# A change to a kernel

A Trainium2 kernel in raw Bass. Each change is traced through the code before it is run; then its result is given, and at the end why.

## The inputs

From the reference program:

~~~python
D_MODEL = 1024
BATCH = 1
SEQ = 1024
DEPTH = 1
DEC_BATCH = 1
DEC_SEQ = 64
PAST_LEN = 512
CHUNK = 64
D_A = 512
D_B = 512
CONV_A = 31
CONV_B = 3
D_FF = 2816
CONV_F = 3
D_IN = 2 * D_A + 3 * D_B + 2 * D_MODEL
RMS_EPS = 1e-6
LN_EPS = 1e-5
kernel_name = "gated_parallel_conv_streaming_encoder"
_drawn_inputs = setup_inputs
def setup_inputs(seed: int = 0) -> dict:
    key = jax.random.key(seed)
    ks = jax.random.split(key, 24)
    f32 = jnp.float32
    nrm = lambda k, shape, s: jax.random.normal(k, shape, f32) * s
    return {
        "x_prompt": nrm(ks[0], (BATCH, SEQ, D_MODEL), 1.0),
        "x_sample": nrm(ks[1], (DEC_BATCH, DEC_SEQ, D_MODEL), 1.0),
        "cache_conv_a": nrm(ks[2], (DEPTH, DEC_BATCH, CONV_A - 1, D_A), 0.5),
        "cache_conv_b": nrm(ks[3], (DEPTH, DEC_BATCH, CONV_B - 1, D_B), 0.5),
        "cache_ffn_conv": nrm(ks[4], (DEPTH, DEC_BATCH, CONV_F - 1, D_FF), 0.5),
        "norm1_g": 1.0 + nrm(ks[5], (DEPTH, D_MODEL), 0.02),
        "w_in": nrm(ks[6], (DEPTH, D_MODEL, D_IN), D_MODEL ** -0.5),
        "b_gate": nrm(ks[7], (DEPTH, 2 * D_MODEL), 0.02),
        "dw_a": nrm(ks[8], (DEPTH, CONV_A, D_A), CONV_A ** -0.5),
        "b_dw_a": nrm(ks[9], (DEPTH, D_A), 0.02),
        "ln_a_g": 1.0 + nrm(ks[10], (DEPTH, D_A), 0.02),
        "ln_a_b": nrm(ks[11], (DEPTH, D_A), 0.02),
        "w_a_out": nrm(ks[12], (DEPTH, D_A, D_MODEL), D_A ** -0.5),
        "dw_b": nrm(ks[13], (DEPTH, CONV_B, D_B), CONV_B ** -0.5),
        "w_b_out": nrm(ks[14], (DEPTH, D_B, D_MODEL), D_B ** -0.5),
        "w_o": nrm(ks[15], (DEPTH, D_MODEL, D_MODEL), D_MODEL ** -0.5),
        "norm2_g": 1.0 + nrm(ks[16], (DEPTH, D_MODEL), 0.02),
        "w_up": nrm(ks[17], (DEPTH, D_MODEL, 2 * D_FF), D_MODEL ** -0.5),
        "dw_f": nrm(ks[18], (DEPTH, CONV_F, D_FF), CONV_F ** -0.5),
        "w_down": nrm(ks[19], (DEPTH, D_FF, D_MODEL), D_FF ** -0.5),
        "final_g": 1.0 + nrm(ks[20], (D_MODEL,), 0.02),
    }
def setup_inputs(seed=0):
    import zlib
    import numpy as np
    out = dict(_drawn_inputs(seed))
    spreads = {}
    factors = {'b_gate': 8.0,
     'b_dw_a': 4.783,
     'ln_a_g': 7.39,
     'ln_a_b': 8.0,
     'norm2_g': 2.858,
     'final_g': 8.677,
     'cache_conv_b': 3.299}
    for name, (base, spread) in spreads.items():
        noise = np.random.default_rng([zlib.crc32(name.encode()), seed]).standard_normal(out[name].shape)
        drawn = base * np.exp(spread * noise) if base else spread * noise
        out[name] = __import__('jax').numpy.asarray(drawn.astype(out[name].dtype))
    for name, factor in factors.items():
        out[name] = (out[name] * factor).astype(out[name].dtype)
    return out
~~~

## The kernel

This version passes the check below. Parts that the changes do not touch are left out, as marked.

~~~python
from contextlib import ExitStack
import concourse.bass as bass
from concourse import mybir
F32 = mybir.dt.float32
F32R = mybir.dt.float32r
ALU = mybir.AluOpType
ACT = mybir.ActivationFunctionType
P = 128
CHUNKS = 3
def streaming_encoder(nc: bass.Bass, ins, outs):
    D = ins["x_prompt"].shape[2]
    NP = ins["x_prompt"].shape[1]
    NS = ins["x_sample"].shape[1]
    TAPS_A, DA = ins["dw_a"].shape[1:]
    TAPS_B, DB = ins["dw_b"].shape[1:]
    TAPS_F, DF = ins["dw_f"].shape[1:]
    RMS_EPS, LN_EPS = 1e-6, 1e-5
    KD, KA, KB, KF = D // P, DA // P, DB // P, DF // P
    HA, H = TAPS_A - 1, TAPS_B - 1
    assert TAPS_F == TAPS_B == 3 and KA == KB == 4 and KD == 8 and KF % 2 == 0
    P0 = 2 * H
    S0 = P0 + NP
    W = S0 + NS
    CW = W // CHUNKS
    assert CW * CHUNKS == W and CW % 2 == 0 and CW <= 512
    UW = 2 * HA + NP + NS
    CVW = UW - HA
    US = 2 * HA + NP
    CS = HA + NP
    TILES = [(0, r, P, P0 + r) for r in range(0, NP, P)] + [(1, 0, NS, S0)]
    NT = len(TILES)
    SW = NT * P
    T3 = NT // CHUNKS
    CUTS = [P0] + [P0 + T3 * P * c for c in range(1, CHUNKS)] + [W]
# ... lines 35 to 40 left out
    N_WO = N_P2 + 2 * KD
    N_F = N_WO + KD
    G = KF // 2
    X_A, Y_A = 0, NT // 2
    X_B, Y_B = X_A + KA, Y_A + KA
    X_P1, Y_P1 = X_B + 3 * KB // 2, Y_B + 3 * KB // 2
    X_P2, Y_P2 = X_P1 + KD, Y_P1 + KD
# ... lines 48 to 54 stand in the diff
    S_LNR = S_VAR + 1
    S_XT = S_LNR + 2
    S_STATE = S_XT + NT
    S_MS = S_STATE + 1
# ... lines 59 to 64 stand in the diff
        [("dw_a", TAPS_A * KA), ("b_dw_a", KA)],
        [("cache_conv_a", HA * KA), ("cache_conv_b", H * KB)],
# ... lines 67 to 71 left out
        pack_rows.append(sum(r for _, r in pack))
        assert pack_rows[-1] <= P and n % 2 == 0
        for name, rows in pack:
# ... lines 75 to 79 left out
    def place(name, shape, dtype, offset=None):
        size = 4
        for s in shape[1:]:
            size *= s
        if offset is None:
            offset = at[0]
            at[0] += -(-size // 64) * 64
            assert at[0] <= nc.sbuf_usable_end
# ... lines 88 to 120 stand in the diff
    EB = EA + CVW
    EC = EB + SW
# ... lines 123 to 126 left out
    stream = res[:, :].rearrange("p (c n) -> p c n", c=KD)
    x_slot = [xr[:, s * D:(s + 1) * D] for s in range(3)]
# ... lines 129 to 135 stand in the diff
    ST_B = 2 * HA * KA
    ST_F = ST_B + 2 * H * KB
    def every(ap, first, count, step, k):
        return ap[:, first:first + count * step].rearrange("p (r c) -> p r c", c=step)[:, :, bass.ds(k, 1)]
# ... lines 140 to 148 stand in the diff
        x_in = [sem(f"x_in{s}") for s in range(3)]
        xr_in = [sem(f"xr_in{s}") for s in range(2)]
        params_in, g1_in, gf_in = sem("params_in"), sem("g1_in"), sem("gf_in")
        w_in = [sem("w_in0"), sem("w_in1")]
        wd_in = sem("wd_in")
        stored = sem("stored")
# ... lines 155 to 161 stand in the diff
        warm = sem("warm")
        ss_done, sq_done, silu_done, state_done = sem("ss_done"), sem("sq_done"), sem("silu_done"), sem("state_done")
        xhat_done, hist_done, u_part, tap_done = sem("xhat_done"), sem("hist_done"), sem("u_part"), sem("tap_done")
        b_step, ln_step, prod_done, stat_step = sem("b_step"), sem("ln_step"), sem("prod_done"), sem("stat_step")
        f_step, y_done = sem("f_step"), sem("y_done")
        wo_part, added_part = sem("wo_part"), sem("added_part")
        value_part, ac_part, qhi_part, qlo_part = sem("value_part"), sem("ac_part"), sem("qhi_part"), sem("qlo_part")
        last_added = sem("last_added")
        def last_wo(c):
            return (wo_part, c + 1) if c < CHUNKS - 1 else (unit_done, N_F)
        def last_wo_added(c):
            return (added_part, c + 1) if c < CHUNKS - 1 else (y_out, Y_F0)
        LAST_BANKS = 4
        TURN_BEFORE = [(1, 1), (1, 3), (1, 7), (2, 1), (2, 4), (2, 6)]
        NORM_AFTER = [(1, 4), (1, 6), (2, 2), (2, 4)]
        def rows3(ap):
            return ap.rearrange("p (c n) -> p c n", c=CHUNKS)
        def bank(b):
            return b[:, :, 0:CW]
# ... lines 181 to 186 left out
        def output_banks(t):
            b, first_bank = OUT_BANKS[t]
            return b[0:TILES[t][2], first_bank:first_bank + 2, :].rearrange("p b n -> p (b n)")
# ... lines 190 to 193 left out
        w_up_cols = ins["w_up"].rearrange("l (k p) c -> p (l k) c", p=P)
# ... lines 195 to 203 left out
        def _(sp):
# ... lines 205 to 210 left out
            def load(src, c, n0, per=0, i=0, first=False):
                s, k = n0 % 2, src.shape[1]
                if not first:
                    n = n0 + per * i
                    sp.wait_ge(wlo_done, n - 1)
                sp.dma_start(w_raw[:, s, 0:k * P].rearrange("p (k c) -> p k c", k=k),
                             src[:, :, bass.ds(c, P)]).then_inc(w_in[s], 16)
# ... lines 218 to 226 left out
            for k, pack in enumerate(PACKS):
                r = 0
                for name, rows in pack:
                    src = ins[name]
                    dims = " ".join("abcd"[:len(src.shape) - 1])
                    src = src.rearrange(f"{dims} (k p) -> ({dims} k) p", p=P)
# ... lines 233 to 242 left out
            for n0, gate, proj in ((N_P1, GB, w_b_cols), (N_P2, GA, w_a_cols)):
                with sp.Fori(1, KD // 2 + 1) as i:
                    load(w_in_cols, gate - 2 * P + 2 * P * i, n0 - 4, 4, i)
                    load(w_in_cols, gate - P + 2 * P * i, n0 - 3, 4, i)
                    load(proj, 2 * P * i - 2 * P, n0 - 2, 4, i)
                    load(proj, 2 * P * i - P, n0 - 1, 4, i)
# ... lines 249 to 263 stand in the diff
            for s, group in enumerate(("p", "s")):
                sp.dma_start(outs[f"new_conv_a_{group}"].rearrange("l b r (c p) -> (l b r c) p", p=P),
# ... lines 266 to 277 left out
        def _(pool):
# ... lines 279 to 302 left out
            pool.wait_ge(qlo_done, KB + 2 * KA)
            pool.memset(stream[:, :, 0:P0], 0.0).then_inc(pads_done, 1)
            pool.wait_ge(s_full, S_XT + NT - SKIP)
# ... lines 306 to 311 stand in the diff
                                   ALU.mult, ALU.add).then_inc(mean_done, 1)
# ... lines 313 to 316 left out
        def _(pe):
            def products(dst, w_at, a, cols, k, first, last):
                hi, lo = a
# ... lines 320 to 330 stand in the diff
                start = cols[0] - (c * CW if cuts is None else cuts[c])
# ... lines 332 to 348 stand in the diff
                    if c < len(hooks) and hooks[c]:
                        hooks[c]()
            def turn_params():
                pe.wait_ge(params_in, 16 * sum(len(p) for p in PACKS))
                pe.wait_ge(s_out, S_COLS)
                for k, rows in enumerate(pack_rows):
                    last = pe.transpose(S[:, 0, pack_at[k]:pack_at[k] + rows], packs[0:rows, k, :],
                                        ident[0:rows, 0:rows])
                last.then_inc(s_full, 1)
            def turn_input(t):
                rows = TILES[t][2]
                pe.wait_ge(xhat_done, t + 1)
                b, first_bank, free = (Y, 1, y_out) if t % 2 else (S, 0, s_out)
                if t >= 2:
                    pe.wait_ge(free, t // 2)
                for k in range(KD):
                    last = pe.transpose(b[:, first_bank + k // 4, (k % 4) * P:(k % 4) * P + rows],
# ... lines 366 to 376 left out
                def before(k):
                    if k == 0:
                        turned(need[c])
                    for t in turns.get((n, c, k), ()):
                        turn_input(t)
# ... lines 382 to 480 left out
            def ffn_in(c):
                return lambda k: pe.wait_ge(hlo_done, KD + KD * c + k + 1)
            def rms_columns():
# ... lines 484 to 486 left out
            def rms_row(part):
                def run():
                    if part == 0:
                        pe.wait_ge(stat_step, KD + 2)
# ... lines 491 to 520 stand in the diff
            pe.wait_ge(f_step, F_STEPS * (KF - 1) + 1)
            pe.wait_ge(s_out, S_FST)
            pe.transpose(S[0:2 * H * KF, 0, 0:P], state[:, ST_F:], ident[:, :]).then_inc(s_full, 1)
            def turn_output(t):
                _, _, rows, c0 = TILES[t]
# ... lines 526 to 531 left out
                for k in range(KD):
# ... lines 533 to 535 left out
                    pe.wait_ge(last_added, added)
# ... lines 537 to 544 stand in the diff
                    if (c, m) in TURN_BEFORE:
                        turn_output(TURN_BEFORE.index((c, m)))
                    j = c * KD + m
                    if j >= LAST_BANKS:
                        pe.wait_ge(last_added, j - LAST_BANKS + 1)
                    elif j < CHUNKS:
# ... lines 551 to 557 stand in the diff
        @block.scalar
        def _(act):
# ... lines 560 to 725 left out
            act.activation(state_rows[0:HA * KA, 0:2, :].rearrange("p a n -> p (a n)"), S[0:HA * KA, 0, 0:2 * P],
                           ACT.Copy).then_inc(state_done, 1)
# ... lines 728 to 789 stand in the diff
                if t >= XHAT:
# ... lines 791 to 794 left out
            def input_lo(t):
                _, _, rows, c0 = TILES[t]
# ... lines 797 to 872 left out
                def conv(a, b, done):
                    out = v_row[:, a:b]
                    dve.tensor_scalar(out, bw_in[:, a - H:b - H], col("dw_b", c), None, ALU.mult).then_inc(b_step, 1)
                    for k in range(1, TAPS_B):
                        dve.wait_ge(b_step, done + k)
                        dve.scalar_tensor_tensor(out, bw_in[:, a - H + k:b - H + k], col("dw_b", k * KB + c), out,
                                                 ALU.mult, ALU.add).then_inc(b_step, 1)
# ... lines 880 to 988 left out
            def add_residual(i, u):
                bk, out = ((X, x_out), (Y, y_out))[u]
# ... lines 991 to 998 left out
            with dve.Fori(0, KD // 2 - 1) as i:
                for u in range(2):
                    split_lo(N_WO + 2 + u, 2, i)
                    add_residual(i, u)
                    add_squares(i, u)
            i = KD // 2 - 1
            split_lo(N_WO + 2, 2, i)
            add_residual(i, 0)
            add_squares(i, 0)
            for c in range(CHUNKS):
                part = slice(c * CW, (c + 1) * CW)
                dve.wait_ge(*last_wo(c))
                dve.tensor_tensor(stream[:, KD - 1, part], Y[:, c, 0:CW], stream[:, KD - 1, part],
                                  ALU.add).then_inc(last_wo_added(c)[0], 1)
                for k in range(KD):
# ... lines 1014 to 1033 stand in the diff
                    dve.scalar_tensor_tensor(out, src, col("dw_f", k * KF + f), out,
                                             ALU.mult, ALU.add).then_inc(f_step, 1)
            def conv(f, k):
                if k:
                    dve.wait_ge(f_step, F_STEPS * f + 1 + k)
                conv_tap(f, k, P0, W)
# ... lines 1040 to 1046 stand in the diff
                    conv_tap(f, small, S0, S0 + H)
# ... lines 1048 to 1113 stand in the diff
            dve.wait_ge(f_step, F_STEPS * KF)
            for c in range(CHUNKS):
                part = slice(CUTS[c], CUTS[c + 1])
# ... lines 1117 to 1123 stand in the diff
                dve.scalar_tensor_tensor(out_rows[0:rows, t, :], output_banks(t), rs[0:rows, t:t + 1],
                                         gf_row[0:rows, :], ALU.mult, ALU.mult).then_inc(y_done, 1)
            dve.wait_ge(gf_in, 16)
            for c in range(CHUNKS):
# ... lines 1128 to 1134 stand in the diff
                    if (c, m) in NORM_AFTER:
                        final_norm(NORM_AFTER.index((c, m)))
            for t in range(len(NORM_AFTER), NT):
                final_norm(t)
_INS = ["x_prompt", "x_sample", "cache_conv_a", "cache_conv_b", "cache_ffn_conv", "norm1_g", "w_in", "b_gate",
# ... lines 1140 to 1143 left out
def kernel(**inputs):
# ... lines 1145 to 1154 left out
        depth, batch, rows, width = inputs[f"cache_{name}"].shape
        shapes[f"new_{name}_p"] = (depth, inputs["x_prompt"].shape[0], rows, width)
        shapes[f"new_{name}_s"] = (depth, batch, rows, width)
    ins = {n: nc.dram_tensor(f"in_{n}", arrays[f"in_{n}"].shape, F32, kind="ExternalInput").ap() for n in _INS}
# ... lines 1159 to 1162 left out
~~~

## The check

Each version is built for the chip and then run in the instruction-level simulator with its race detector on. The run must end, and the outputs must be finite and agree with the reference within bounds. A version can fail by a data race, a semaphore race, a deadlock, NaN or inf, wrong values, a read of memory that it has not written, or a refusal by the build. The simulator fills memory that was never written with NaN and refuses most reads of bytes that still belong to an earlier tile.

## Change 1, to the kernel above

~~~diff
--- before.py
+++ after.py
@@ -48,7 +48,7 @@
     X_WO, Y_WO = X_P2 + KD, Y_P2 + KD
     X_F0, Y_F0 = X_WO + KD // 2, Y_WO + KD // 2
     X_F1, Y_F1 = X_F0 + 2, Y_F0 + 2
-    X_DL = X_F1 + 6 * (G - 1)
+    X_DL = X_F1 + 2 * (G - 1)
     S_COLS = (NT + 1) // 2
     S_MEAN = S_COLS + 1
     S_VAR = S_MEAN + 2
@@ -59,6 +59,13 @@
     S_R2 = S_MS + 1
     S_FST = S_R2 + 2
     S_END = S_FST + 1
+    HN, MH, MW = (W - P0) // 2, KD // 2, KD // 2 * P
+    assert 2 * HN == W - P0 and HN % 4 == 0 and HN // 2 >= 256 and 2 * MW == D
+    M1, M2, M3, M4, M5, M6, M7 = range(7)
+    DOWN = [(m, j) for m in range(MH) for j in (M5, M1, M6, M2, M7, M3, M4)]
+    ND = len(DOWN)
+    RING = [CHUNKS + 1, 2 * CHUNKS, CHUNKS - 1, 0]
+    assert CHUNKS == 3 and ND % len(RING) == 0
     SKIP = (NT + 1) // 2
     Q_F = KB + 2 * KA
     PACKS = [
@@ -88,33 +95,27 @@
         return nc.alloc_sbuf_tensor_at(name, shape, dtype, offset=offset), offset
     h_hi, h_at = place("h_hi", [P, KD, W], F32R)
     h_lo, _ = place("h_lo", [P, KD, W], F32R)
-    q_hi, _ = place("q_hi", [P, KA, W], F32R)
-    q_lo, _ = place("q_lo", [P, KA, W], F32R)
-    mid, mid_at = place("mid", [P, KD * W], F32)
-    res, _ = place("res", [P, KD * W], F32)
-    w_raw, _ = place("w_raw", [P, 2, KD * P], F32)
-    w_hi, _ = place("w_hi", [P, 2, KD * P], F32R)
-    w_lo, _ = place("w_lo", [P, 2, KD * P], F32R)
-    t0, _ = place("t0", [P, W], F32)
-    t1, _ = place("t1", [P, W], F32)
-    xr, _ = place("xr", [P, 3 * D], F32)
     cols, _ = place("cols", [P, NC], F32)
     ident, _ = place("ident", [P, P], F32)
     ones, _ = place("ones", [P, P], F32)
     state, _ = place("state", [P, 2 * H * (KB + KF) + 2 * HA * KA], F32)
     state_rows, _ = place("state_rows", [P, 4, P], F32)
     stats, _ = place("stats", [P, 64], F32)
+    q_hi, q_at = place("q_hi", [P, KA, W], F32R)
+    q_lo, _ = place("q_lo", [P, KA, W], F32R)
+    mid, mid_at = place("mid", [P, KD * W], F32)
+    res, _ = place("res", [P, KD * W], F32)
+    w_raw, w_raw_at = place("w_raw", [P, 2, KD * P], F32)
+    w_hi, _ = place("w_hi", [P, 2, KD * P], F32R)
+    w_lo, w_lo_at = place("w_lo", [P, 2, KD * P], F32R)
+    t0, _ = place("t0", [P, W], F32)
+    t1, _ = place("t1", [P, W], F32)
+    xr, _ = place("xr", [P, 3 * D], F32)
     U_AT = KD * W - KA * UW
     u_in = mid[:, U_AT:].rearrange("p (c n) -> p c n", c=KA)
     merged = mid[:, :].rearrange("p (c n) -> p c n", c=KD)
     XHAT = 4
     assert XHAT * D <= U_AT
-    wd_raw = mid[:, 0:2 * D]
-    wd_hi, _ = place("wd_hi", [P, 2, D], F32R, mid_at + 4 * 2 * D)
-    wd_lo, _ = place("wd_lo", [P, 2, D], F32R, mid_at + 4 * 4 * D)
-    rb2 = mid[:, 6 * D:6 * D + W]
-    gf_row = mid[:, 6 * D + SW:7 * D + SW]
-    assert 7 * D + SW <= KD * W
     out_rows, _ = place("out_rows", [P, NT, D], F32, h_at)
     cv = res[:, 0:KA * CVW].rearrange("p (c n) -> p c n", c=KA)
     EA = KA * CVW
@@ -129,7 +130,45 @@
     sq = [xr[:, 0:CVW], xr[:, SW:SW + CVW]]
     diag = xr[:, SW:2 * SW]
     sq2 = xr[:, 0:SW]
-    sl, ac = xr[:, 0:W], xr[:, W:2 * W]
+    here = [q_at]
+    def stack(name, shape, dtype, over=None):
+        size = 4
+        for n in shape[1:]:
+            size *= n
+        offset = here[0]
+        if over is None:
+            here[0] += -(-size // 32) * 32
+            assert here[0] <= nc.sbuf_usable_end
+        else:
+            offset = over
+        return nc.alloc_sbuf_tensor_at(name, shape, dtype, offset=offset), offset
+    qk, qk_at = stack("qk", [P, 2, W], F32)
+    qk_lo, _ = stack("qk_lo", [P, 2, W], F32R, qk_at)
+    qt, qt_at = stack("qt", [P, 3, HN], F32)
+    qt_lo, _ = stack("qt_lo", [P, 3, HN], F32R, qt_at)
+    qb_hi, qb_at = stack("qb_hi", [P, 7, HN], F32R)
+    sum7, _ = stack("sum7", [P, MH, HN], F32)
+    wk, wk_at = stack("wk", [P, 4, MW], F32)
+    wk_lo, _ = stack("wk_lo", [P, 4, MW], F32R, wk_at)
+    ws, ws_at = stack("ws", [P, 3, MW], F32)
+    ws_lo, _ = stack("ws_lo", [P, 3, MW], F32R, ws_at)
+    wb_hi, wb_at = stack("wb_hi", [P, 7, MW], F32R)
+    assert here[0] <= mid_at + 4 * KD * W
+    wf_lo, _ = stack("wf_lo", [P, 2, KD * P], F32R, w_raw_at)
+    here[0] = w_lo_at
+    tf0, _ = stack("tf0", [P, W], F32)
+    tf1, _ = stack("tf1", [P, W], F32)
+    rb2_t, _ = stack("rb2", [P, W], F32)
+    sum1, _ = stack("sum1", [P, MH, HN], F32)
+    sum6, _ = stack("sum6", [P, MH, HN], F32)
+    qf_hi, _ = stack("qf_hi", [P, 2, W], F32R, qk_at)
+    qf_lo, _ = stack("qf_lo", [P, 2, W], F32R, qb_at)
+    ac_t, _ = stack("ac", [P, W], F32, qt_at)
+    wd_hi, _ = stack("wd_hi", [P, 2, D], F32R, wb_at)
+    gf_t, _ = stack("gf_row", [P, D], F32, ws_at)
+    sq_out, _ = stack("sq_out", [P, D], F32, h_at + 4 * NT * D)
+    rb2, sl, ac, gf_row = rb2_t[:, :], tf1[:, :], ac_t[:, :], gf_t[:, :]
+    wd_raw = wk[:, :, :].rearrange("p b c -> p (b c)")
     ss, ms, rs = stats[:, 0:NT], stats[:, NT:2 * NT], stats[:, 2 * NT:3 * NT]
     m9, r9 = stats[:, 3 * NT:4 * NT], stats[:, 4 * NT:5 * NT]
     half = stats[:, 5 * NT:6 * NT]
@@ -140,9 +179,8 @@
     def col(name, k):
         return cols[:, bass.ds(C[name] + k, 1)]
     with ExitStack() as ctx:
-        X = ctx.enter_context(nc.psum_tensor("X", [P, CHUNKS, 512], F32))
-        Y = ctx.enter_context(nc.psum_tensor("Y", [P, CHUNKS, 512], F32))
-        S = ctx.enter_context(nc.psum_tensor("S", [P, 2, 512], F32))
+        XYS = ctx.enter_context(nc.psum_tensor("XYS", [P, 2 * CHUNKS + 2, 512], F32))
+        X, Y, S = XYS[:, 0:CHUNKS, :], XYS[:, CHUNKS:2 * CHUNKS, :], XYS[:, 2 * CHUNKS:, :]
         S_flat = S[:, :, :].rearrange("p b n -> p (b n)")
         def sem(name):
             return ctx.enter_context(nc.semaphore(name))
@@ -155,7 +193,9 @@
         x_out, y_out, s_out = sem("x_out"), sem("y_out"), sem("s_out")
         unit_done, down_done, s_full, xt_done = sem("unit_done"), sem("down_done"), sem("s_full"), sem("xt_done")
         whi_done, wlo_done = sem("whi_done"), sem("wlo_done")
-        wdhi_done, wdlo_done = sem("wdhi_done"), sem("wdlo_done")
+        wdhi_done, wdlo_done, ws_done = sem("wdhi_done"), sem("wdlo_done"), sem("ws_done")
+        qt_done, qbhi_done, qblo_done = sem("qt_done"), sem("qbhi_done"), sem("qblo_done")
+        sums_zero, down_added, block_done = sem("sums_zero"), sem("down_added"), sem("block_done")
         hhi_done, hlo_done = sem("hhi_done"), sem("hlo_done")
         qhi_done, qlo_done = sem("qhi_done"), sem("qlo_done")
         const_done, mean_done, rs_done, pads_done = sem("const_done"), sem("mean_done"), sem("rs_done"), sem("pads_done")
@@ -249,15 +289,31 @@
             with sp.Fori(0, KD // 2) as i:
                 load(w_o_cols, 2 * P * i, N_WO, 2, i)
                 load(w_o_cols, 2 * P * i + P, N_WO + 1, 2, i)
-            with sp.Fori(0, G) as i:
-                load(w_up_cols, 2 * P * i, N_F, 4, i)
-                load(w_up_cols, DF + 2 * P * i, N_F + 1, 4, i)
-                load(w_up_cols, 2 * P * i + P, N_F + 2, 4, i)
-                load(w_up_cols, DF + 2 * P * i + P, N_F + 3, 4, i)
-                sp.wait_ge(hlo_done, KD)
+            def load_up(c, n0, i=0, in_place=True):
+                s = n0 % 2
+                if in_place:
+                    sp.wait_ge(unit_done, n0 - 1 + 4 * i)
+                else:
+                    sp.wait_ge(wlo_done, n0 - 1)
+                sp.dma_start(w_raw[:, s, :].rearrange("p (k c) -> p k c", k=KD),
+                             w_up_cols[:, :, bass.ds(c, P)]).then_inc(w_in[s], 16)
+            def load_down(i):
                 sp.dma_start(wd_raw.rearrange("p (k c) -> p k c", k=2),
                              w_down_rows[bass.ds(i, 1), :, :, :].rearrange("g p k c -> p (g k) c")
                              ).then_inc(wd_in, 16)
+            load_up(0, N_F, in_place=False)
+            load_up(DF, N_F + 1, in_place=False)
+            load_up(P, N_F + 2)
+            sp.wait_ge(hlo_done, KD)
+            load_down(0)
+            load_up(DF + P, N_F + 3)
+            with sp.Fori(1, G) as i:
+                load_up(2 * P * i, N_F, i)
+                load_up(DF + 2 * P * i, N_F + 1, i)
+                load_up(2 * P * i + P, N_F + 2, i)
+                sp.wait_ge(down_done, ND * i)
+                load_down(i)
+                load_up(DF + 2 * P * i + P, N_F + 3, i)
             sp.dma_start(gf_row, ins["final_g"].rearrange("(a d) -> a d", a=1).to_broadcast([P, D])).then_inc(gf_in, 16)
             n_out = 0
             sp.wait_ge(s_out, S_STATE + 1)
@@ -306,6 +362,11 @@
             pool.memset(sq2, 0.0).then_inc(stat_step, 1)
             pool.wait_ge(s_out, S_MS + 1)
             pool.tensor_tensor(r9, m9, half, ALU.pow).then_inc(rs_done, 1)
+            pool.wait_ge(hlo_done, KD)
+            pool.memset(sum7[:, :, :], 0.0).then_inc(sums_zero, 1)
+            pool.wait_ge(s_out, S_R2 + 2)
+            for total in (sum1, sum6):
+                pool.memset(total[:, :, :], 0.0).then_inc(sums_zero, 1)
             for t, (_, _, rows, _) in enumerate(TILES):
                 pool.wait_ge(ss_done, NT + t + 1)
                 pool.tensor_scalar(ms[0:rows, t:t + 1], ss[0:rows, t:t + 1], 1.0 / D, RMS_EPS,
@@ -320,11 +381,11 @@
                 for p, (w, act) in enumerate(((w_at[0], hi), (w_at[0], lo), (w_at[1], hi))):
                     done = pe.matmul(dst, w, act[:, k, cols[0]:cols[1]], start=(first and p == 0), stop=(last and p == 2))
                 return done
-            def unit_weights(slot, k):
-                return w_hi[:, slot, k * P:(k + 1) * P], w_lo[:, slot, k * P:(k + 1) * P]
+            def unit_weights(slot, k, lo=w_lo):
+                return w_hi[:, slot, k * P:(k + 1) * P], lo[:, slot, k * P:(k + 1) * P]
             def third(c):
                 return (P0 if c == 0 else c * CW), (c + 1) * CW
-            def chunk(b, c, slot, k_tiles, hi, lo, before=None, cuts=None, pads=False):
+            def chunk(b, c, slot, k_tiles, hi, lo, before=None, cuts=None, pads=False, w_low=w_lo):
                 cols = third(c) if cuts is None else (cuts[c], cuts[c + 1])
                 if pads:
                     cols = (c * CW, cols[1])
@@ -332,17 +393,18 @@
                 for k in range(k_tiles):
                     if before:
                         before(k)
-                    last = products(b[:, c, start:start + cols[1] - cols[0]], unit_weights(slot, k), (hi, lo), cols, k,
-                                    k == 0, k == k_tiles - 1)
+                    last = products(b[:, c, start:start + cols[1] - cols[0]], unit_weights(slot, k, w_low), (hi, lo),
+                                    cols, k, k == 0, k == k_tiles - 1)
                 return last
-            def unit(n0, per, i, free, uses, k_tiles, hi, lo, hooks=(), before=None, part=None, cuts=None):
+            def unit(n0, per, i, free, uses, k_tiles, hi, lo, hooks=(), before=None, part=None, cuts=None, w_low=w_lo,
+                     order=range(CHUNKS)):
                 slot = n0 % 2
                 b = (X, Y)[slot]
                 pe.wait_ge(wlo_done, n0 + 1 + per * i)
                 pe.wait_ge(free, uses)
-                for c in range(CHUNKS):
-                    last = chunk(b, c, slot, k_tiles, hi, lo, before and before(c), cuts)
-                    if c == CHUNKS - 1:
+                for c in order:
+                    last = chunk(b, c, slot, k_tiles, hi, lo, before and before(c), cuts, w_low=w_low)
+                    if c == order[-1]:
                         last.then_inc(unit_done, 1)
                     elif part:
                         last.then_inc(part, 1)
@@ -491,30 +553,47 @@
                     pe.wait_ge(s_out, S_R2 + part)
                     row_of(diag, part)()
                 return run
-            unit(N_F, 0, 0, x_out, X_F0, KD, h_hi, h_lo, (None, None, rms_columns), before=ffn_in)
-            unit(N_F + 1, 0, 0, y_out, Y_F0, KD, h_hi, h_lo, (rms_row(0), rms_row(1)))
-            unit(N_F + 2, 0, 0, x_out, X_F0 + 1, KD, h_hi, h_lo)
-            unit(N_F + 3, 0, 0, y_out, Y_F0 + 1, KD, h_hi, h_lo)
+            unit(N_F, 0, 0, x_out, X_F0, KD, h_hi, h_lo, (None, None, rms_columns), before=ffn_in, w_low=wf_lo)
+            unit(N_F + 1, 0, 0, y_out, Y_F0, KD, h_hi, h_lo, (rms_row(0), rms_row(1)), w_low=wf_lo)
+            unit(N_F + 2, 0, 0, x_out, X_F0 + 1, KD, h_hi, h_lo, w_low=wf_lo)
+            unit(N_F + 3, 0, 0, y_out, Y_F0 + 1, KD, h_hi, h_lo, w_low=wf_lo)
             def down_weights(k, m):
-                return wd_hi[:, k, m * P:(m + 1) * P], wd_lo[:, k, m * P:(m + 1) * P]
+                return wd_hi[:, k, m * P:(m + 1) * P], wk_lo[:, 2 * k + m // MH, m % MH * P:(m % MH + 1) * P]
+            W_AT = {M1: (wk_lo, 0, 0), M7: (wk_lo, 1, 1), M2: (wk_lo, 2, 2), M4: (wk_lo, 3, 3),
+                    M5: (ws_lo, 0, 4), M6: (ws_lo, 1, 5), M3: (ws_lo, 2, 6)}
+            Q_AT = {M1: (qk_lo, 0, P0, 0), M7: (qk_lo, 0, P0 + HN, 1), M2: (qk_lo, 1, P0, 2), M3: (qk_lo, 1, P0 + HN, 3),
+                    M5: (qt_lo, 0, 0, 4), M6: (qt_lo, 1, 0, 5), M4: (qt_lo, 2, 0, 6)}
+            def block_product(idx, m, j):
+                w_low, w_k, w_h = W_AT[j]
+                q_low, q_k, q_0, q_h = Q_AT[j]
+                rows = slice(m * P, (m + 1) * P)
+                for c in range(2):
+                    a, b = c * HN // 2, (c + 1) * HN // 2
+                    dst = XYS[:, RING[idx % len(RING)] + c, 0:HN // 2]
+                    pe.matmul(dst, wb_hi[:, w_h, rows], qb_hi[:, q_h, a:b], start=True, stop=False)
+                    pe.matmul(dst, wb_hi[:, w_h, rows], q_low[:, q_k, q_0 + a:q_0 + b], start=False, stop=False)
+                    last = pe.matmul(dst, w_low[:, w_k, rows], qb_hi[:, q_h, a:b], start=False, stop=True)
+                last.then_inc(down_done, 1)
             def down(group, x_use, y_use):
-                pe.wait_ge(wdlo_done, group + 1)
-                pe.wait_ge(qlo_done, KB + 2 * KA + 2 * group + 2)
-                for m in range(KD):
-                    b, free, uses = ((Y, y_out, y_use), (X, x_out, x_use))[m % 2]
-                    pe.wait_ge(free, uses + m // 2)
-                    for c in range(CHUNKS):
-                        for k in range(2):
-                            last = products(b[:, c, third(c)[0] - c * CW:CW], down_weights(k, m), (q_hi, q_lo),
-                                            third(c), k, k == 0, k == 1)
-                    last.then_inc(down_done, 1)
+                pe.wait_ge(wdlo_done, 2 * group + 2)
+                pe.wait_ge(qblo_done, 4 * group + 4)
+                pe.wait_ge(y_out, y_use)
+                pe.wait_ge(s_out, S_R2 + 2)
+                for idx, (m, j) in enumerate(DOWN):
+                    if idx == 2:
+                        pe.wait_ge(x_out, x_use)
+                    if idx >= len(RING):
+                        pe.wait_ge(down_added, ND * group + idx - len(RING) + 1)
+                    block_product(idx, m, j)
             def ffn_units(i, **value_unit):
-                xb, yb = X_F1 - 6 + 6 * i, Y_F1 - 6 + 6 * i
-                unit(N_F, 4, i, x_out, xb, KD, h_hi, h_lo)
+                xb, yb = X_F1 - 2 + 2 * i, Y_F1 - 2 + 2 * i
+                unit(N_F, 4, i, x_out, xb, KD, h_hi, h_lo, w_low=wf_lo)
                 down(i - 1, xb + 1, yb)
-                unit(N_F + 1, 4, i, y_out, yb + 4, KD, h_hi, h_lo)
-                unit(N_F + 2, 4, i, x_out, xb + 5, KD, h_hi, h_lo)
-                unit(N_F + 3, 4, i, y_out, yb + 5, KD, h_hi, h_lo, **value_unit)
+                pe.wait_ge(down_added, ND * i - 3)
+                unit(N_F + 1, 4, i, y_out, yb, KD, h_hi, h_lo, w_low=wf_lo, order=(1, 2, 0),
+                     before=lambda c: (lambda k: pe.wait_ge(down_added, ND * i)) if c == 0 else None)
+                unit(N_F + 2, 4, i, x_out, xb + 1, KD, h_hi, h_lo, w_low=wf_lo)
+                unit(N_F + 3, 4, i, y_out, yb + 1, KD, h_hi, h_lo, w_low=wf_lo, **value_unit)
             with pe.Fori(1, G - 1) as i:
                 ffn_units(i)
             ffn_units(G - 1, part=value_part, cuts=CUTS)
@@ -537,8 +616,8 @@
                     last = pe.transpose(b[0:rows, first_bank + k // 4, (k % 4) * P:(k % 4 + 1) * P],
                                         stream[:, k, c0:c0 + rows], ident[:, :])
                 last.then_inc(xt_done, 1)
-            pe.wait_ge(wdlo_done, G)
-            pe.wait_ge(qlo_done, Q_F + 2 * G - 1)
+            pe.wait_ge(wdlo_done, 2 * (G - 1) + 1)
+            pe.wait_ge(qlo_done, Q_F + 1)
             for c in range(CHUNKS):
                 pe.wait_ge(qlo_part, c + 1)
                 for m in range(KD):
@@ -551,7 +630,7 @@
                         pe.wait_ge(x_out, X_DL)
                     for k in range(2):
                         last = products((X, Y)[j % LAST_BANKS // CHUNKS][:, j % LAST_BANKS % CHUNKS, 0:CUT_LEN[c]],
-                                        down_weights(k, m), (q_hi, q_lo), (CUTS[c], CUTS[c + 1]), k, k == 0, k == 1)
+                                        down_weights(k, m), (qf_hi, qf_lo), (CUTS[c], CUTS[c + 1]), k, k == 0, k == 1)
                     last.then_inc(down_done, 1)
             for t in range(NT - T3, NT):
                 turn_output(t)
@@ -728,62 +807,79 @@
             act.activation(state_rows[0:2 * H * KB, 2, :], S[0:2 * H * KB, 0, 2 * P:3 * P], ACT.Copy).then_inc(s_out, 1)
             def silu(f):
                 act.wait_ge(f_step, F_STEPS * f + F_STEPS - 1)
-                act.activation(sl, t1[:, :], ACT.Silu).then_inc(silu_done, 1)
-            def ffn_hi(f, u, out, use):
-                act.wait_ge(out, use)
-                act.activation(q_hi[:, u, :], ac, ACT.Copy).then_inc(qhi_done, 1)
-            def split_down(g):
-                act.wait_ge(wd_in, 16 * g + 16)
-                act.wait_ge(down_done, KD * g)
+                act.activation(sl, tf1[:, :], ACT.Silu).then_inc(silu_done, 1)
+            def ffn_hi(use):
+                act.wait_ge(y_out, use)
+                act.activation(qf_hi[:, 0, :], ac, ACT.Copy).then_inc(qhi_done, 1)
+            def split_down():
+                act.wait_ge(wd_in, 16 * G)
+                act.wait_ge(down_done, ND * (G - 1))
                 act.activation(wd_hi[:, :, :].rearrange("p k c -> p (k c)"), wd_raw, ACT.Copy).then_inc(wdhi_done, 1)
+            def down_blocks_hi(g):
+                act.wait_ge(ws_done, 4 * g + 4)
+                act.activation(wb_hi[:, 0:4, :], wk[:, :, :], ACT.Copy).then_inc(wdhi_done, 1)
+                act.activation(wb_hi[:, 4:7, :], ws[:, :, :], ACT.Copy).then_inc(wdhi_done, 1)
+            def value_hi(g, u, use):
+                act.wait_ge(y_out, use)
+                if u == 0:
+                    act.activation(qb_hi[:, 0, :], qk[:, 0, P0:P0 + HN], ACT.Copy).then_inc(qbhi_done, 1)
+                    act.wait_ge(qt_done, 4 * g + 1)
+                    act.activation(qb_hi[:, 4, :], qt[:, 0, :], ACT.Copy).then_inc(qbhi_done, 1)
+                else:
+                    act.activation(qb_hi[:, 2:4, :].rearrange("p b n -> p (b n)"), qk[:, 1, P0:W],
+                                   ACT.Copy).then_inc(qbhi_done, 1)
+                    act.wait_ge(qt_done, 4 * g + 2)
+                    act.activation(qb_hi[:, 1, :], qk[:, 0, P0 + HN:W], ACT.Copy).then_inc(qbhi_done, 1)
+                    act.wait_ge(qt_done, 4 * g + 4)
+                    act.activation(qb_hi[:, 5:7, :], qt[:, 1:3, :], ACT.Copy).then_inc(qbhi_done, 1)
             split_hi(N_F + 2)
             copy_row(rb2, S_R2, 0, 1.0, W)
             copy_row(rb2, S_R2, 1, 1.0, W)
             silu(0)
             split_hi(N_F + 3)
-            split_down(0)
-            ffn_hi(0, 0, y_out, Y_F0 + 1)
+            value_hi(0, 0, Y_F0 + 1)
+            down_blocks_hi(0)
             split_hi(N_F + 4)
             silu(1)
             split_hi(N_F + 5)
-            ffn_hi(1, 1, y_out, Y_F0 + 2)
+            value_hi(0, 1, Y_F0 + 2)
             with act.Fori(1, G - 1) as i:
-                yb = Y_F1 - 6 + 6 * i
+                yb = Y_F1 - 2 + 2 * i
                 split_hi(N_F + 2, 4, i)
                 silu(2 * i)
                 split_hi(N_F + 3, 4, i)
-                split_down(i)
-                ffn_hi(2 * i, 0, y_out, yb + 5)
+                value_hi(i, 0, yb + 1)
+                act.wait_ge(down_done, ND * i)
+                down_blocks_hi(i)
                 split_hi(N_F + 4, 4, i)
                 silu(2 * i + 1)
                 split_hi(N_F + 5, 4, i)
-                ffn_hi(2 * i + 1, 1, y_out, yb + 6)
+                value_hi(i, 1, yb + 2)
             i = G - 1
-            yb = Y_F1 - 6 + 6 * i
             split_hi(N_F + 2, 4, i)
             silu(2 * i)
             split_hi(N_F + 3, 4, i)
-            split_down(i)
-            ffn_hi(2 * i, 0, y_out, yb + 5)
+            split_down()
+            ffn_hi(Y_F1 - 1 + 2 * i)
             silu(2 * i + 1)
             for c in range(CHUNKS):
                 act.wait_ge(ac_part, c + 1)
-                act.activation(q_hi[:, 1, CUTS[c]:CUTS[c + 1]], ac[:, CUTS[c]:CUTS[c + 1]], ACT.Copy).then_inc(qhi_part, 1)
+                act.activation(qf_hi[:, 1, CUTS[c]:CUTS[c + 1]], ac[:, CUTS[c]:CUTS[c + 1]], ACT.Copy).then_inc(qhi_part, 1)
             act.wait_ge(s_full, S_FST + 1 - SKIP)
             act.activation(state_rows[0:2 * H * KF, 3, :], S[0:2 * H * KF, 0, 0:P], ACT.Copy).then_inc(s_out, 1)
             for t, (_, _, rows, _) in enumerate(TILES):
                 act.wait_ge(xt_done, NT + t + 1)
                 act.wait_ge(ss_done, NT + t)
-                act.activation(t0[0:rows, 0:D], output_banks(t), ACT.Square,
+                act.activation(sq_out[0:rows, :], output_banks(t), ACT.Square,
                                accum_out=ss[0:rows, t:t + 1]).then_inc(ss_done, 1)
         @block.vector
         def _(dve):
             def sub(out, full, hi, done):
                 dve.tensor_tensor(out, full, hi.bitcast(F32), ALU.subtract).then_inc(done, 1)
-            def split_lo(n0, per=0, i=0, k_tiles=KD):
+            def split_lo(n0, per=0, i=0, k_tiles=KD, lo=w_lo):
                 s, n = n0 % 2, k_tiles * P
                 dve.wait_ge(whi_done, n0 + 1 + per * i)
-                sub(w_lo[:, s, 0:n], w_raw[:, s, 0:n], w_hi[:, s, 0:n], wlo_done)
+                sub(lo[:, s, 0:n], w_raw[:, s, 0:n], w_hi[:, s, 0:n], wlo_done)
             def normalise(t):
                 rows = TILES[t][2]
                 dve.wait_ge(rs_done, t + 1)
@@ -1014,20 +1110,23 @@
                     dve.wait_ge(hhi_done, NT + KD + c * KD + k + 1)
                     dve.scalar_tensor_tensor(h_lo[:, k, part], stream[:, k, part], col("norm2_g", k),
                                              h_hi[:, k, part].bitcast(F32), ALU.mult, ALU.subtract).then_inc(hlo_done, 1)
-            split_lo(N_WO + 3, 2, i)
+            split_lo(N_WO + 3, 2, i, lo=wf_lo)
             add_squares(i, 1)
             moments(S_MS, D, RMS_EPS)
             diagonals(stat_step, NT + 2)
-            def gate(f, n, use):
+            dve.tensor_tensor(stream[:, 0:MH, P0 + HN:W], stream[:, 0:MH, P0 + HN:W], stream[:, MH:KD, P0 + HN:W],
+                              ALU.subtract).then_inc(block_done, 1)
+            def gate(f, n):
                 dve.wait_ge(unit_done, n + 1)
-                dve.tensor_tensor(rows3(t0[:, :]), bank(X), rows3(rb2), ALU.mult).then_inc(x_out, 1)
+                dve.tensor_tensor(rows3(tf0[:, :]), bank(X), rows3(rb2), ALU.mult).then_inc(x_out, 1)
+            def keep_state(f, use):
                 dve.wait_ge(x_out, use + 1)
                 for s, c0 in enumerate((P0 + NP - H, W - H)):
                     st = dve.tensor_copy(every(state, ST_F + s * H * KF, H, KF, f),
-                                         t0[:, c0:c0 + H].rearrange("p (r a) -> p r a", a=1))
+                                         tf0[:, c0:c0 + H].rearrange("p (r a) -> p r a", a=1))
                 st.then_inc(f_step, 1)
             def conv_tap(f, k, a, b):
-                out, src = t1[:, a:b], t0[:, a - H + k:b - H + k]
+                out, src = tf1[:, a:b], tf0[:, a - H + k:b - H + k]
                 if k == 0:
                     dve.tensor_scalar(out, src, col("dw_f", f), None, ALU.mult).then_inc(f_step, 1)
                 else:
@@ -1040,7 +1139,7 @@
                 if k < TAPS_F - 1:
                     return
                 dve.wait_ge(f_step, F_STEPS * f + 1 + TAPS_F)
-                dve.tensor_copy(t0[:, S0 - H:S0].rearrange("p (r a) -> p r a", a=1),
+                dve.tensor_copy(tf0[:, S0 - H:S0].rearrange("p (r a) -> p r a", a=1),
                                 every(cols, C["cache_ffn_conv"], H, KF, f)).then_inc(f_step, 1)
                 for small in range(TAPS_F):
                     dve.wait_ge(f_step, F_STEPS * f + 2 + TAPS_F + small)
@@ -1048,66 +1147,112 @@
             def scale_silu(f):
                 dve.wait_ge(silu_done, KA + 1 + f)
                 dve.tensor_tensor(sl, sl, rb2, ALU.mult).then_inc(f_step, 1)
-            def value(f, n):
+            def value(f, n, dst):
                 dve.wait_ge(f_step, F_STEPS * f + F_STEPS)
                 dve.wait_ge(unit_done, n + 1)
-                dve.tensor_tensor(rows3(ac), bank(Y), rows3(sl), ALU.mult).then_inc(y_out, 1)
-            def ffn_lo(f, u):
-                dve.wait_ge(qhi_done, Q_F + f + 1)
-                sub(q_lo[:, u, :], ac, q_hi[:, u, :], qlo_done)
-            def split_down(g):
-                dve.wait_ge(wdhi_done, g + 1)
-                sub(wd_lo[:, :, :].rearrange("p k c -> p (k c)"), wd_raw,
+                dve.tensor_tensor(rows3(dst), bank(Y), rows3(sl), ALU.mult).then_inc(y_out, 1)
+            def ffn_lo():
+                dve.wait_ge(qhi_done, Q_F + 1)
+                sub(qf_lo[:, 0, :], ac, qf_hi[:, 0, :], qlo_done)
+            def split_down():
+                dve.wait_ge(wdhi_done, 2 * (G - 1) + 1)
+                sub(wk_lo[:, :, :].rearrange("p b c -> p (b c)"), wd_raw,
                     wd_hi[:, :, :].rearrange("p k c -> p (k c)"), wdlo_done)
-            def add_down(g, m):
-                bk, out = ((Y, y_out), (X, x_out))[m % 2]
-                dve.wait_ge(down_done, KD * g + m + 1)
-                x = rows3(stream[:, m, :])
-                dve.tensor_tensor(x, bank(bk), x, ALU.add).then_inc(out, 1)
-            split_lo(N_F + 2)
-            dve.wait_ge(s_out, S_R2 + 2)
-            gate(0, N_F, X_F0)
-            for k in range(TAPS_F):
-                conv(0, k)
-            split_lo(N_F + 3)
-            scale_silu(0)
-            value(0, N_F + 1)
-            split_down(0)
-            ffn_lo(0, 0)
-            split_lo(N_F + 4)
-            gate(1, N_F + 2, X_F0 + 1)
-            for k in range(TAPS_F):
-                conv(1, k)
-            split_lo(N_F + 5)
-            scale_silu(1)
-            value(1, N_F + 3)
-            ffn_lo(1, 1)
-            def ffn_group(i, last=False):
-                xb = X_F1 - 6 + 6 * i
-                gate(2 * i, N_F + 4 * i, xb)
-                split_lo(N_F + 2, 4, i)
-                conv(2 * i, 0)
-                for m in range(KD):
-                    add_down(i - 1, m)
-                    if m + 1 < TAPS_F:
-                        conv(2 * i, m + 1)
-                    if m == 4:
-                        scale_silu(2 * i)
-                split_lo(N_F + 3, 4, i)
-                split_down(i)
-                value(2 * i, N_F + 1 + 4 * i)
-                ffn_lo(2 * i, 0)
-                if not last:
-                    split_lo(N_F + 4, 4, i)
-                gate(2 * i + 1, N_F + 2 + 4 * i, xb + 5)
+            B11, B12, B21, B22 = (qk[:, k, P0 + n * HN:P0 + (n + 1) * HN] for k in range(2) for n in range(2))
+            T1, T2, T4, T3 = qt[:, 0, :], qt[:, 1, :], qt[:, 2, :], B12
+            A11, A21, A12, A22 = (wk[:, n, :] for n in range(4))
+            S1, S2, S4, S3 = ws[:, 0, :], ws[:, 1, :], ws[:, 2, :], A21
+            def down_sums(g):
+                dve.wait_ge(wd_in, 16 * g + 16)
+                dve.tensor_tensor(S1, A21, A22, ALU.add).then_inc(ws_done, 1)
+                dve.tensor_tensor(S3, A11, A21, ALU.subtract).then_inc(ws_done, 1)
+                dve.wait_ge(ws_done, 4 * g + 1)
+                dve.tensor_tensor(S2, S1, A11, ALU.subtract).then_inc(ws_done, 1)
+                dve.wait_ge(ws_done, 4 * g + 3)
+                dve.tensor_tensor(S4, A12, S2, ALU.subtract).then_inc(ws_done, 1)
+            def down_blocks_lo(g):
+                dve.wait_ge(wdhi_done, 2 * g + 1)
+                sub(wk_lo[:, :, :], wk[:, :, :], wb_hi[:, 0:4, :], wdlo_done)
+                dve.wait_ge(wdhi_done, 2 * g + 2)
+                sub(ws_lo[:, :, :], ws[:, :, :], wb_hi[:, 4:7, :], wdlo_done)
+            def first_sum(g, use):
+                dve.wait_ge(y_out, use)
+                dve.tensor_tensor(T1, B12, B11, ALU.subtract).then_inc(qt_done, 1)
+            def first_sum_lo(g):
+                dve.wait_ge(qbhi_done, 5 * g + 2)
+                sub(qt_lo[:, 0, :], T1, qb_hi[:, 4, :], qblo_done)
+            def other_sums(g, use):
+                dve.wait_ge(y_out, use)
+                dve.tensor_tensor(T3, B22, B12, ALU.subtract).then_inc(qt_done, 1)
+                dve.wait_ge(qt_done, 4 * g + 2)
+                dve.tensor_tensor(T2, T3, B11, ALU.add).then_inc(qt_done, 1)
+                dve.wait_ge(qt_done, 4 * g + 3)
+                dve.tensor_tensor(T4, B21, T2, ALU.subtract).then_inc(qt_done, 1)
+            def values_lo(g):
+                dve.wait_ge(qbhi_done, 5 * g + 4)
+                dve.wait_ge(qt_done, 4 * g + 4)
+                sub(qk_lo[:, 1, P0:W], qk[:, 1, P0:W], qb_hi[:, 2:4, :].rearrange("p b n -> p (b n)"), qblo_done)
+                sub(qk_lo[:, 0, P0:W], qk[:, 0, P0:W], qb_hi[:, 0:2, :].rearrange("p b n -> p (b n)"), qblo_done)
+                dve.wait_ge(qbhi_done, 5 * g + 5)
+                sub(qt_lo[:, 1:3, :], qt[:, 1:3, :], qb_hi[:, 5:7, :], qblo_done)
+            C11, C12 = stream[:, 0:MH, P0:P0 + HN], stream[:, 0:MH, P0 + HN:W]
+            C21, C22 = stream[:, MH:KD, P0:P0 + HN], stream[:, MH:KD, P0 + HN:W]
+            ADDED_TO = {M1: sum1, M2: C11, M3: C12, M4: C21, M5: C22, M6: sum6, M7: sum7}
+            def add_blocks(g):
+                for idx, (m, j) in enumerate(DOWN):
+                    dve.wait_ge(down_done, ND * g + idx + 1)
+                    x = ADDED_TO[j][:, m, :].rearrange("p (c n) -> p c n", c=2)
+                    b = RING[idx % len(RING)]
+                    dve.tensor_tensor(x, XYS[:, b:b + 2, 0:HN // 2], x, ALU.add).then_inc(down_added, 1)
+            def join_blocks():
+                def add(x, y, after):
+                    dve.wait_ge(block_done, after)
+                    dve.tensor_tensor(x, x, y, ALU.add).then_inc(block_done, 1)
+                dve.wait_ge(down_added, ND * (G - 1))
+                add(C12, C22, 1)
+                add(C11, sum1[:, :, :], 1)
+                add(sum6[:, :, :], sum1[:, :, :], 1)
+                add(C12, sum6[:, :, :], 4)
+                add(sum7[:, :, :], sum6[:, :, :], 4)
+                add(C21, sum7[:, :, :], 6)
+                add(C22, sum7[:, :, :], 6)
+            def ffn_group(i, first=False, last=False):
+                xb, yb = X_F1 - 2 + 2 * i, Y_F1 - 2 + 2 * i
+                gate(2 * i, N_F + 4 * i)
+                if not first:
+                    add_blocks(i - 1)
+                split_lo(N_F + 2, 4, i, lo=wf_lo)
+                keep_state(2 * i, xb)
+                for k in range(TAPS_F):
+                    conv(2 * i, k)
+                scale_silu(2 * i)
+                value(2 * i, N_F + 1 + 4 * i, ac if last else qk[:, 0, :])
+                split_lo(N_F + 3, 4, i, lo=wf_lo)
+                if last:
+                    split_down()
+                    ffn_lo()
+                else:
+                    first_sum(i, yb + 1)
+                    down_sums(i)
+                    first_sum_lo(i)
+                    down_blocks_lo(i)
+                    split_lo(N_F + 4, 4, i, lo=wf_lo)
+                gate(2 * i + 1, N_F + 2 + 4 * i)
+                keep_state(2 * i + 1, xb + 1)
                 for k in range(TAPS_F):
                     conv(2 * i + 1, k)
-                if not last:
-                    split_lo(N_F + 5, 4, i)
                 scale_silu(2 * i + 1)
-                if not last:
-                    value(2 * i + 1, N_F + 3 + 4 * i)
-                    ffn_lo(2 * i + 1, 1)
+                if last:
+                    join_blocks()
+                else:
+                    value(2 * i + 1, N_F + 3 + 4 * i, qk[:, 1, :])
+                    other_sums(i, yb + 2)
+                    split_lo(N_F + 5, 4, i, lo=wf_lo)
+                    values_lo(i)
+            dve.wait_ge(s_out, S_R2 + 2)
+            ffn_group(0, first=True)
+            dve.wait_ge(sums_zero, 3)
+            dve.wait_ge(block_done, 1)
             with dve.Fori(1, G - 1) as i:
                 ffn_group(i)
             ffn_group(G - 1, last=True)
@@ -1117,7 +1262,7 @@
                 dve.wait_ge(*((value_part, c + 1) if c < CHUNKS - 1 else (unit_done, N_F + 4 * G)))
                 dve.tensor_tensor(ac[:, part], Y[:, c, 0:CUT_LEN[c]], sl[:, part], ALU.mult).then_inc(ac_part, 1)
                 dve.wait_ge(qhi_part, c + 1)
-                sub(q_lo[:, 1, part], ac[:, part], q_hi[:, 1, part], qlo_part)
+                sub(qf_lo[:, 1, part], ac[:, part], qf_hi[:, 1, part], qlo_part)
             def final_norm(t):
                 rows = TILES[t][2]
                 dve.wait_ge(rs_done, NT + 2 + t + 1)
@@ -1128,7 +1273,7 @@
                 part = slice(CUTS[c], CUTS[c + 1])
                 for m in range(KD):
                     j = c * KD + m
-                    dve.wait_ge(down_done, KD * (G - 1) + j + 1)
+                    dve.wait_ge(down_done, ND * (G - 1) + j + 1)
                     dve.tensor_tensor(stream[:, m, part],
                                       (X, Y)[j % LAST_BANKS // CHUNKS][:, j % LAST_BANKS % CHUNKS, 0:CUT_LEN[c]],
                                       stream[:, m, part], ALU.add).then_inc(last_added, 1)
~~~

### Trace

1. The diff, hunk by hunk.
   - Constants: X_DL, `HN, MH, MW`, `DOWN`, `RING`.
   - Placement: `q_hi` to `xr` now follow the small tensors. A second `stack` overlays `qk`, `qt`, `qb_hi`, `sum7`, `wk`, `ws`, `wb_hi` on q/mid, `wf_lo` on `w_raw`, and `tf0`, `tf1`, `rb2`, `sum1`, `sum6` from `w_lo_at`.
   - PSUM: X, Y, S become views of one 8-bank `XYS`.
   - Semaphores: `ws_done`, `qt_done`, `qbhi_done`, `qblo_done`, `sums_zero`, `down_added`, `block_done`.
   - SP: `load_up` waits on `unit_done`; `load_down` is reordered.
   - Pool: memsets of three sums.
   - PE: `w_low` and `order` arguments, seven-product `down`, new waits in `ffn_units`, `qf_*` in the tail.
   - ACT: `down_blocks_hi`, `value_hi`, `sq_out`.
   - DVE: `lo=wf_lo` on several `split_lo` calls, `keep_state`, block sums, `add_blocks`, `join_blocks`, tail renames.

2. Numbers. D=1024, P0=4, W=1092, CW=364, NT=9, KD=8, KF=22, G=11. HN=544, so each half is 272 columns; MW=512; ND=28, divisible by 4. `RING=[4,6,2,0]`: idx 0 uses Y1,Y2; idx 1 uses S; idx 2 uses X2,Y0; idx 3 uses X0,X1. Each 272-column fp32 product is 1088 bytes, inside a 2 KiB bank. The constant asserts hold.

3. Space. `w_lo`, `t0`, `t1`, `xr` took 8192+4416+4416+12288 = 29312 bytes. The overlay takes 3×4384+2×8704 = 30560 bytes, 1248 more. Everything before `w_lo` comes to 195840 bytes plus `cols`, so the end is 226400 plus `cols` (roughly 1.7 KB) plus any base. The partition has 229376 active bytes. The exact `NC`, base and `sbuf_usable_end` are in unprinted lines, so the margin is thin and stays open; the visible terms still fit.

4. Does `down` reuse a bank too early? For group i-1 the PE waits `y_out` at `y_use`, `s_out` at S_R2+2, and before idx 2 `x_out` at xb+1, which follows the gate's read of X. From idx 4 on it waits `down_added` at ND*group+idx-3, which means idx-4 has been added. At idx 4 that is one addition, so Y1,Y2 are free.

5. Does `unit(N_F + 1)` enter Y too early? It waits `down_added` at ND*i-3, so idx 24 (Y1,Y2) has been added. Order (1,2,0) writes Y1 and Y2 first; for c=0 the `before` lambda waits ND*i, which covers idx 26 on Y0. `order[-1]` is 0, so `unit_done` comes from the final chunk. This is ordered.

6. Are the low weights where each unit reads them? `wf_lo` shares bytes with `w_raw`, and `w_lo` is a different place. The PE's first FFN unit is `unit(N_F, ..., before=ffn_in, w_low=wf_lo)`. Its low part must therefore have been written through `wf_lo`, slot N_F%2.
   The DVE's splits around the output projection: the loop `dve.Fori(0, KD // 2 - 1)` with `split_lo(N_WO + 2 + u, 2, i)` covers N_WO+2 to N_WO+7. Then i=3:
   `split_lo(N_WO + 2, 2, i)` is unit N_WO+8, and `N_F = N_WO + KD` makes that N_F.
   `split_lo(N_WO + 3, 2, i, lo=wf_lo)` is unit N_F+1.
   The first of these lies outside the hunks, so it keeps the default `lo=w_lo`.

7. What follows for unit N_F? `w_raw[:, slot]` still holds the full loaded weights, because `sub(lo[...], w_raw, w_hi, wlo_done)` wrote its difference into `w_lo`. The wait `wlo_done >= N_F+1` is met all the same. `products` then adds w_hi·h_hi, w_hi·h_lo and (full w)·h_hi, about twice the correct gate. Could a later writer repair the bytes? `load_up(P, N_F + 2)` only refills the slot after `unit_done` reaches N_F+1. The later splits are for N_F+1 and above. So f=0's gate is doubled on every schedule.
   `keep_state(0, ...)` copies this into the state, so channels 0–127 of new_ffn_conv come out doubled. SiLU of the doubled convolution also enters the down product. The values are finite.

8. A second question: the gate reads `bank(X)`, columns 0:364, while `third(0)` makes the unit write chunk 0 only from column 4. `conv_tap(f, k, P0, W)` reads `tf0[:, 2:4]` as the prompt's left padding, so X0 columns 2,3 times rb2 must be zero there. The old `down` wrote `third(c)[0] - c * CW:CW`, which spared those columns. The new one writes `XYS[:, RING[...] + c, 0:HN // 2]`, and idx 27 leaves product M4 of m=3 in X0 columns 0–271. No printed line clears them before the gate of f=3 in group 1. What set the zeros originally is in left-out lines, but rb2 comes from a power of a mean plus epsilon and does not look like zero. This most likely corrupts prompt rows 0 and 1, again with finite values.

9. The sums. T1=B12-B11, T3=B22-B12 in place of B12, T2=T3+B11, T4=B21-T2. T3 overwrites B12 only after `first_sum`, earlier on the same engine and followed by waits on its ACT copy (`qbhi_done` at 5g+2). S3 overwrites A21 while S1's read of A21 is the DVE instruction just before it, with no wait between them; the operands match element for element. `ws_done` 4g+1 precedes S2 and 4g+3 precedes S4. The sign trick C12-=C22 followed by `add(C12, C22, 1)` takes the old C22 out and puts the joined M5 in.

10. Overlays and Pool. `sum1` and `sum6` cover sq2 and diag; their memset waits `s_out` at S_R2+2, after the row matmuls have read diag. `sum7` waits `hlo_done` at KD, past the merge stage. `dve.wait_ge(sums_zero, 3)` precedes the first `add_blocks`. `load_down(i)` waits `down_done` at ND*i, after the PE's reads of `wk_lo`.

11. Progress. At i=1 the SP needs `unit_done` for N_F+2 before `load_up(2 * P * i, N_F, i)`, and group 0 gives it without group 1's data. `down(0)` follows unit N_F of group 1, whose splits come at the end of group 0. No cycle shows.

12. Weighing. The mismatch between `w_lo` and `wf_lo` for unit N_F is certain and direct: a state output is off by about a factor of two. The padding columns are a second, later value fault. Ordering looks sound; the open alternative is a build refusal over the thin space or over raw fp32 bytes read as F32R. The forecast is finite but wrong values.

Verdict before the run: it gives wrong values (chance of passing: 4 in 100).

### Result

The version read memory that it had not written, or went out of bounds.

~~~text
RuntimeError: Attempt to read data for sbuf tensor wf_lo_79 (id: 36) accessed memory that's potentially conflicting with
  - w_raw_61 (line 95, 
~~~

## Trying a fix

Step 6: `split_lo(N_WO + 2, 2, i)` writes unit N_F into `w_lo`, leaving `wf_lo_79` as `w_raw_61` (cut message). Give it `lo=wf_lo`. Likewise `silu` reads never-written `tf1[:, 0:P0]`, hence a memset; for step 8, products move to columns P0 onward, sparing the pads.

~~~diff
--- before.py
+++ after.py
@@ -366,4 +366,5 @@
             pool.memset(sum7[:, :, :], 0.0).then_inc(sums_zero, 1)
             pool.wait_ge(s_out, S_R2 + 2)
+            pool.memset(tf1[:, 0:P0], 0.0).then_inc(sums_zero, 1)
             for total in (sum1, sum6):
                 pool.memset(total[:, :, :], 0.0).then_inc(sums_zero, 1)
@@ -570,5 +571,5 @@
                 for c in range(2):
                     a, b = c * HN // 2, (c + 1) * HN // 2
-                    dst = XYS[:, RING[idx % len(RING)] + c, 0:HN // 2]
+                    dst = XYS[:, RING[idx % len(RING)] + c, P0:P0 + HN // 2]
                     pe.matmul(dst, wb_hi[:, w_h, rows], qb_hi[:, q_h, a:b], start=True, stop=False)
                     pe.matmul(dst, wb_hi[:, w_h, rows], q_low[:, q_k, q_0 + a:q_0 + b], start=False, stop=False)
@@ -836,4 +837,5 @@
             copy_row(rb2, S_R2, 0, 1.0, W)
             copy_row(rb2, S_R2, 1, 1.0, W)
+            act.wait_ge(sums_zero, 4)
             silu(0)
             split_hi(N_F + 3)
@@ -1099,5 +1101,5 @@
                     add_squares(i, u)
             i = KD // 2 - 1
-            split_lo(N_WO + 2, 2, i)
+            split_lo(N_WO + 2, 2, i, lo=wf_lo)
             add_residual(i, 0)
             add_squares(i, 0)
@@ -1204,5 +1206,5 @@
                     x = ADDED_TO[j][:, m, :].rearrange("p (c n) -> p c n", c=2)
                     b = RING[idx % len(RING)]
-                    dve.tensor_tensor(x, XYS[:, b:b + 2, 0:HN // 2], x, ALU.add).then_inc(down_added, 1)
+                    dve.tensor_tensor(x, XYS[:, b:b + 2, P0:P0 + HN // 2], x, ALU.add).then_inc(down_added, 1)
             def join_blocks():
                 def add(x, y, after):
@@ -1252,5 +1254,5 @@
             dve.wait_ge(s_out, S_R2 + 2)
             ffn_group(0, first=True)
-            dve.wait_ge(sums_zero, 3)
+            dve.wait_ge(sums_zero, 4)
             dve.wait_ge(block_done, 1)
             with dve.Fori(1, G - 1) as i:
~~~

Unit N_F now reads bytes written through `wf_lo`. Pool's three further memsets follow the row copies on ACT, so ACT's wait for 4 on `sums_zero` closes no cycle. Products end at column 276, inside a 512-column bank, and columns 0 to 3 keep their contents. A later overlay or ordering fault in the large change could still show; the known value faults are closed. Chance of passing: 77 in 100.

The patched version passed the check.

The pass confirms that the three repairs together suffice; none was run alone, so the `tf1` memset and the moved columns are not separately proven. The patched version was not run on a chip. It cures the fault and keeps every part of the change. It orders a little more than the faults need: `silu(0)` now also waits for the memsets of `sum1` and `sum6`. Letting the first `unit(N_F, ...)` read `w_lo` would, by the code, mend the weights too (not run).

## Why change 1 failed

The deciding rule is the check's own: most reads of bytes that still belong to an earlier tile are refused. `wlo_done` counts splits and does not say which tensor received them, so a met wait did not protect the read. Before the change the split and the PE both used `w_lo`.

A chip would be harmed too, by the code (not run): the gate would come out at roughly twice the intended value.

The trace in hindsight. Steps 6 and 7 found the real cause, and their unit numbers recount correctly. Step 12 went wrong: it ranked finite but wrong values first and assumed that the simulator would let the PE read `wf_lo`. Steps 6 and 7 had already shown that only `w_raw` had written those bytes, so the read is met before any value is compared.

No step visited `act.activation(sl, tf1[:, :], ACT.Silu)`. The convolution writes `tf1` only from P0, and `tf1` starts 4384 bytes into the old 8192-byte `w_lo`. Its first four columns were therefore likely a later refusal of the same kind (no run tested that alone).

Step 8's padding fault is likely real (not run alone), though its view of `rb2` was not proven. The patched version does not have it: its block products go to columns 4 to 275 and spare columns 0 to 3.

Step 11 misplaces one line: the low split for unit N_F of group 1 is `split_lo(N_F + 4, 4, i, lo=wf_lo)`, which stands before the second gate of group 0 and not at the group's end. Its finding of no cycle does not depend on this, since the refill for that split needs only unit N_F+2 to have finished, and that unit does not wait for the second gate.

To carry over. When a change moves an operand to an overlay with a new name, pair each unit's read with the split that writes it, loop tails included, and check that partly written overlays are read only where written. Under this check most stale reads through an overlay are refused before any wrong value is compared.
